# A change to a kernel

A Trainium2 kernel in Tile. Each change is traced through the code before it is run; then its result is given, and at the end why.

## The inputs

From the reference program:

~~~python
D_MODEL = 1024
BATCH = 1
SEQ = 512
DEPTH = 1
GRID_W = 64
NA_HEADS = 16
NA_HEAD_DIM = 64
ATTN_W = NA_HEADS * NA_HEAD_DIM
WIN_R = 8
WIN_C = 16
SSD_EXPAND = 2
D_INNER = SSD_EXPAND * D_MODEL
SSD_HEAD_DIM = 64
SSD_HEADS = D_INNER // SSD_HEAD_DIM
SSD_GROUPS = 8
HEADS_PER_GROUP = SSD_HEADS // SSD_GROUPS
D_STATE = 128
CONV_K = 5
CHUNK = 128
CONV_CH = D_INNER + 2 * SSD_GROUPS * D_STATE
NORM_GROUP = D_INNER // SSD_GROUPS
D_FF = 4 * D_MODEL
N_BRANCH = 2
N_IN = 3 * ATTN_W + D_INNER + CONV_CH + 2 * SSD_HEADS + N_BRANCH * D_MODEL
DN_ALPHA = (2 * DEPTH) ** 0.25
DN_BETA = (8 * DEPTH) ** -0.25
LN_EPS = 1e-5
RMS_EPS = 1e-5
kernel_name = "hybrid_natten_ssd_deepnorm_encoder"
~~~

The reference program's inputs, by name, type and shape:

~~~text
x: float32 [1, 512, 1024]
ln0_g: float32 [1024]
ln0_b: float32 [1024]
w_in: float32 [1, 1024, 11328]
conv_w: float32 [1, 5, 4096]
conv_b: float32 [1, 4096]
a_log: float32 [1, 2, 32]
dt_bias: float32 [1, 2, 32]
d_skip: float32 [1, 32]
ssd_norm_w: float32 [1, 2048]
rpb: float32 [1, 16, 15, 31]
w_attn_br: float32 [1, 1024, 1024]
w_ssd_br: float32 [1, 2048, 1024]
b_gate: float32 [1, 2048]
w_o: float32 [1, 1024, 1024]
ln1_g: float32 [1, 1024]
ln1_b: float32 [1, 1024]
w_ff1: float32 [1, 1024, 4096]
w_ff2: float32 [1, 4096, 1024]
ln2_g: float32 [1, 1024]
ln2_b: float32 [1, 1024]
~~~

## The kernel

This version passes the check below. Parts that the changes do not touch are left out, as marked.

~~~python
from contextlib import ExitStack
import numpy as np
import concourse.bass as bass
import concourse.tile as tile
from concourse import mybir
from concourse._compat import with_exitstack
F32 = mybir.dt.float32
F32R = mybir.dt.float32r
I32 = mybir.dt.int32
AF = mybir.ActivationFunctionType
ALU = mybir.AluOpType
PSUM = bass.MemoryType.PSUM
DRAM = bass.MemoryType.DRAM
P = 128
S = 512
D = 1024
NT = S // P
KD = D // P
D_INNER = 2048
D_FF = 4096
NH = 16
HD = 64
GW = 64
G = 8
HPG = 4
SH = 32
CT = 32
OFF_Q, OFF_K, OFF_V, OFF_Z = 0, 1024, 2048, 3072
OFF_X, OFF_B, OFF_C, OFF_DT, OFF_G = 5120, 7168, 8192, 9216, 9280
ALPHA = 2.0 ** 0.25
EPS = 1e-5
RPB_W = 48
POOLK = 1
AFT = (0, 5)
BANKS = {"mm": 2, "tr": 2, "cb": 1, "yd": 1, "so": 2}
PC_CW = 0
PC_CB = PC_CW + CT * 5
PC_BG = PC_CB + CT
PC_NW = PC_BG + 16
PC_G0 = PC_NW + 16
# ... lines 41 to 43 left out
PC_N = PC_B1 + KD
CC_ID = 0
CC_TF = 128
CC_TB = 256
CC_MI = 384
CC_M0 = 640
CC_N = 896
@with_exitstack
def encoder_layer(ctx, tc, x, w_in, w_attn_br, w_ssd_br, w_o, w_ff1, w_ff2, pcols, rows64,
                  d_skip, ln_rows, rpb_pad, consts, lmask, out, dbg=None):
    nc = tc.nc
    def dump(name, ap):
        if dbg is not None and name in dbg:
            nc.sync.dma_start(dbg[name], ap)
    cp = ctx.enter_context(tc.tile_pool(name="cp", bufs=1))
    wp = ctx.enter_context(tc.tile_pool(name="wp", bufs=2))
    dp = ctx.enter_context(tc.tile_pool(name="dp", bufs=1, space=DRAM))
    psx = ctx.enter_context(tc.tile_pool(name="psx", bufs=1, space=PSUM))
    def split_weights(parts, nk, ncol, name, hi, lo, eng=nc.vector, pool=None, after=None):
        st = (pool or wp).tile([P, nk, ncol], F32, tag="ws", name=f"ws_{name}")
# ... lines 64 to 71 left out
        for i, k in enumerate((slice(0, hk), slice(hk, nk))):
            with tc.issue_after(after[i]) if after else ExitStack():
                nc.scalar.activation(hi[:, k], st[:, k], AF.Copy)
            (eng[i] if isinstance(eng, tuple) else eng).tensor_tensor(out=lo[:, k], in0=st[:, k], in1=hi[:, k].bitcast(F32),
                              op=ALU.subtract)
        return hi, lo
    def weights(parts, nk, ncol, name, eng=nc.vector, pool=None, after=None):
        hi = (pool or wp).tile([P, nk, ncol], F32R, tag="wh", name=f"wh_{name}")
        lo = (pool or wp).tile([P, nk, ncol], F32R, tag="wl", name=f"wl_{name}")
        return split_weights(parts, nk, ncol, name, hi, lo, eng, pool, after)
    def mm3(o, lh, ll, rh, rl, start, stop):
        nc.tensor.matmul(o, lh, rh, start=start, stop=False)
        nc.tensor.matmul(o, ll, rh, start=False, stop=False)
        nc.tensor.matmul(o, lh, rl, start=False, stop=stop)
    def rsqrt(pool, v, n, name, keep=None):
        vh = pool.tile([P, n], F32, tag="rs_v", bufs=2, name=f"rs_v_{name}")
        nc.vector.tensor_scalar(out=vh, in0=v, scalar1=EPS, scalar2=None, op0=ALU.add)
        y = pool.tile([P, n], F32, tag="rs_y", bufs=2, name=f"rs_y_{name}") if keep is None else keep
        nc.vector.tensor_scalar(out=y.bitcast(I32), in0=vh.bitcast(I32), scalar1=-0.5,
                                scalar2=float(0x5F3759DF), op0=ALU.mult, op1=ALU.add)
        t = pool.tile([P, n], F32, tag="rs_t", bufs=2, name=f"rs_t_{name}")
        for _ in range(3):
# ... lines 94 to 96 left out
            nc.vector.scalar_tensor_tensor(out=y, in0=t, scalar=1.5, in1=y, op0=ALU.add,
                                           op1=ALU.mult)
        return y
    def layer_norm_core(pool, src, dst, name, keep=None):
        st = pool.tile([P, 2, 6], F32, tag="ln_st", bufs=2, name=f"ln_st_{name}")
        for j in range(2):
            nc.vector.bn_stats(st[:, j, :], src[:, j * 512 : (j + 1) * 512])
        mv, y = keep or (pool.tile([P, 2], F32, tag="ln_mv", bufs=2, name=f"ln_mv_{name}"), None)
        nc.vector.bn_aggr(mv, st)
        r = rsqrt(pool, mv[:, 1:2], 1, name, y)
        nc.vector.tensor_scalar(out=dst, in0=src, scalar1=mv[:, 0:1], scalar2=r, op0=ALU.subtract,
                                op1=ALU.mult)
    hpool = tc.tile_pool(name="hT", bufs=1, reuse_waits="tile")
    xpool = hpool.__enter__()
    hTh = xpool.tile([P, KD, S], F32R, name="hTh")
    hTl = xpool.tile([P, KD, S], F32R, name="hTl")
    ysacc = xpool.tile([P, KD, S], F32, name="ysacc")
    pa = tc.tile_pool(name="pa", bufs=1, reuse_waits="tile")
    pap = pa.__enter__()
    xts = []
    cst = cp.tile([P, CC_N], F32, name="cst")
    pc = cp.tile([P, PC_N], F32, name="pc")
    for t in range(NT):
        xt = pap.tile([P, D], F32, name=f"xt{t}")
        nc.sync.dma_start(xt, x[t * P : (t + 1) * P, :])
        xts.append(xt)
        if t == 0:
            nc.sync.dma_start(cst[:, CC_ID : CC_ID + P], consts[:, CC_ID : CC_ID + P])
# ... lines 125 to 128 left out
    ones = cp.tile([P, P], F32, name="ones")
    nc.vector.memset(ones, 1.0)
    eps = cp.tile([P, 1], F32, name="eps")
    nc.vector.memset(eps, EPS)
    warm = cp.tile([P, 1], F32, name="warm")
    nc.scalar.activation(warm, eps, AF.Sqrt)
    def to_channels(xn, t0, nt, gcol, bcol, dsth, dstl, pool, name):
        for k in range(KD):
            tp = psx.tile([P, nt, P], F32, tag="tr", bufs=BANKS["tr"], name=f"tp_{name}_{k}")
            for t in range(nt):
                nc.tensor.transpose(tp[:, t, :], xn[t][:, k * P : (k + 1) * P], ident)
            v = pool.tile([P, nt * P], F32, tag="tc_v", bufs=2, name=f"tc_{name}_{k}")
            nc.scalar.activation(v, tp, AF.Identity, bias=pc[:, bcol + k : bcol + k + 1],
                                 scale=pc[:, gcol + k : gcol + k + 1])
            sl = slice(t0 * P, (t0 + nt) * P)
            nc.vector.tensor_copy(dsth[:, k, sl], v)
            nc.vector.tensor_tensor(out=dstl[:, k, sl], in0=v, in1=dsth[:, k, sl].bitcast(F32),
                                    op=ALU.subtract)
    last = {}
    def in_turn(f, *args, **kw):
        e = f.__self__
        with tc.issue_after(last[e]) if e in last else ExitStack():
            last[e] = f(*args, **kw).ins
    v_, a_ = nc.vector, nc.scalar
    sts = [pap.tile([P, 2, 6], F32, name=f"ln0_st{t}") for t in range(NT)]
    mv = cp.tile([P, NT, 2], F32, name="ln0_mv")
    rs = cp.tile([P, NT, 2], F32, name="ln0_rs")
    ln0 = [(mv[:, t, 0:1], rs[:, t, 0:1]) for t in range(NT)]
    xns = [pap.tile([P, D], F32, name=f"xn{t}") for t in range(NT)]
    dtps = psx.tile([P, S], F32, tag="cb", bufs=BANKS["cb"], name="ps_dt")
    wdt = weights([(w_in, 0, OFF_DT, 64)], KD, 64, "dt", nc.gpsimd, pap)
    banks = (("so", "so", "yd", "tr"), ("tr", "mm", "mm", "so"))
    for t2 in range(2):
        toks = (2 * t2, 2 * t2 + 1)
        pr = slice(2 * t2, 2 * t2 + 2)
        for t in toks:
            for j in range(2):
# ... lines 166 to 168 left out
        vh = pap.tile([P, 2], F32, name=f"ln0_v{t2}")
        in_turn(a_.activation, vh, mv[:, pr, 1], AF.Sqrt, bias=eps)
        nv = pap.tile([P, 2], F32, name=f"ln0_n{t2}")
        in_turn(v_.tensor_scalar, out=nv, in0=mv[:, pr, 1], scalar1=EPS, scalar2=-0.5, op0=ALU.add,
                op1=ALU.mult)
        y = rs[:, pr, 0]
        in_turn(v_.reciprocal, y, vh)
        in_turn(v_.tensor_tensor, out=vh, in0=y, in1=y, op=ALU.mult)
        in_turn(v_.tensor_tensor, out=vh, in0=vh, in1=nv, op=ALU.mult)
        in_turn(v_.scalar_tensor_tensor, out=y, in0=vh, scalar=1.5, in1=y, op0=ALU.add, op1=ALU.mult)
        in_turn(v_.scalar_tensor_tensor, out=rs[:, pr, 1], in0=mv[:, pr, 0], scalar=-1.0, in1=y,
                op0=ALU.mult, op1=ALU.mult)
        halves = (slice(0, 512), slice(512, D))
        for t in toks:
            for c in halves:
                if t % 2 == 0:
                    in_turn(v_.tensor_scalar, out=xns[t][:, c], in0=xts[t][:, c],
                            scalar1=mv[:, t, 0:1], scalar2=rs[:, t, 0:1], op0=ALU.subtract,
                            op1=ALU.mult)
                else:
                    in_turn(a_.activation, xns[t][:, c], xts[t][:, c], AF.Identity,
                            scale=rs[:, t, 0:1], bias=rs[:, t, 1:2])
        tps = [psx.tile([P, 2, 2, P], F32, tag=b, bufs=BANKS[b], name=f"tp_h0_{t2}_{i}")
               for i, b in enumerate(banks[t2])]
# ... lines 193 to 199 left out
        after = []
        for half, tpx in enumerate((tps0, tps)):
            sl = slice(half * 256, (half + 1) * 256)
            for k in range(KD):
                v = pap.tile([P, 2 * P], F32, tag="tc_v", bufs=6, name=f"tc_h0_{half}_{k}")
                ins = nc.scalar.activation(v, tpx[k // 2][:, k % 2], AF.Identity,
                                           bias=pc[:, PC_B0 + k : PC_B0 + k + 1],
                                           scale=pc[:, PC_G0 + k : PC_G0 + k + 1])
                if half and k in AFT:
                    after.append(ins.ins)
                eng = nc.gpsimd if k % 2 == POOLK and half == 0 else nc.vector
                nc.vector.tensor_copy(hTh[:, k, sl], v)
                eng.tensor_tensor(out=hTl[:, k, sl], in0=v, in1=hTh[:, k, sl].bitcast(F32),
                                  op=ALU.subtract)
            for k in range(KD):
                mm3(dtps[:64, sl], wdt[0][:, k, :], wdt[1][:, k, :], hTh[:, k, sl], hTl[:, k, sl],
                    k == 0, k == KD - 1)
    dump("hTh", hTh.bitcast(F32))
    def project(ps, w, col, width=P):
        wh, wl = w
        for k in range(KD):
            mm3(ps, wh[:, k, col : col + width], wl[:, k, col : col + width], hTh[:, k, :],
                hTl[:, k, :], k == 0, k == KD - 1)
    def group_weights(g, after=None, eng=None):
        wb = weights([(w_in, 0, OFF_B + g * P, P), (w_in, 0, OFF_C + g * P, P)], KD, 256, f"bc{g}",
                     nc.gpsimd if eng is None else eng, after=after)
        wx = weights([(w_in, 0, OFF_X + g * 256, 256)], KD, 256, f"x{g}", nc.gpsimd)
        return wb, wx
    w0 = group_weights(0, after, (nc.gpsimd, nc.vector))
    nc.sync.dma_start(cst[:, P:CC_N], consts[:, P:CC_N])
    r64 = cp.tile([P, 2, 64], F32, name="r64")
    nc.sync.dma_start(r64, rows64.partition_broadcast(P))
    msk = cp.tile([P, HPG, P], I32, name="msk")
    nc.sync.dma_start(msk, lmask)
    dsk = cp.tile([P, SH], F32, name="dsk")
    nc.sync.dma_start(dsk, d_skip.partition_broadcast(P))
    pa.__exit__(None, None, None)
    sm = tc.tile_pool(name="sm", bufs=1, side="right", reuse_waits="tile")
    smp = sm.__enter__()
    dtT = smp.tile([64, S], F32, tag="tT", name="dtT")
    nc.scalar.activation(dtT, dtps[:64], AF.Copy)
    tp = psx.tile([P, NT, 64], F32, tag="tr", bufs=BANKS["tr"], name="tp_dt")
    for c in range(NT):
        nc.tensor.transpose(tp[:, c, :], dtT[:, c * P : (c + 1) * P], ident[:64, :64])
    def s64(name):
        return smp.tile([P, NT, 64], F32, name=name)
# ... lines 246 to 267 left out
    dt = cp.tile([P, NT, 64], F32, name="dt")
    nc.vector.scalar_tensor_tensor(out=dt.rearrange(f2), in0=xb.rearrange(f2), scalar=0.0,
                                   in1=pp.rearrange(f2), op0=ALU.max, op1=ALU.add)
    ea = smp.tile([P, 64], F32, name="ea")
# ... lines 272 to 286 left out
    pcs = psx.tile([P, 2, NT, 64], F32, tag="cb", bufs=BANKS["cb"], name="pcs")
# ... lines 288 to 292 left out
    acsT = smp.tile([64, S], F32, tag="tT", name="acsT")
    for d, tri in ((0, tri_f), (1, tri_b)):
        pt = psx.tile([P, S], F32, tag="so", bufs=BANKS["so"], name=f"ps_acsT{d}")
# ... lines 296 to 299 left out
    acs_d = dp.tile([G, NT, 2, HPG, P], F32, name="acs_d")
# ... lines 301 to 303 left out
    amd = cp.tile([P, NT, 64], F32, name="amd")
    nc.vector.tensor_tensor(out=amd, in0=acs_ps, in1=ln, op=ALU.subtract)
    eacs = cp.tile([P, NT, 64], F32, name="eacs")
    nc.scalar.activation(eacs, acs_ps, AF.Exp)
    dec = cp.tile([P, NT, 64], F32, name="dec")
    nc.scalar.activation(dec, tot_ps, AF.Exp)
    wst = cp.tile([P, NT, 64], F32, name="wst")
    nc.vector.tensor_tensor(out=wst, in0=tot_ps, in1=amd, op=ALU.subtract)
    nc.scalar.activation(wst, wst, AF.Exp)
    sb = tc.tile_pool(name="sb", bufs=1, reuse_waits="tile")
    sbp = sb.__enter__()
    dump("dt", dt)
    dump("eacs", eacs)
    def by_dir(t, c, g):
        return t[:, c, :].rearrange("p (d h) -> p d h", d=2)[:, :, g * HPG : (g + 1) * HPG]
    def conv(ps, ct, name):
        acc = sbp.tile([P, S], F32, tag="cv", bufs=8, name=f"cv_{name}")
        def tap(j):
            return pc[:, PC_CW + ct * 5 + j : PC_CW + ct * 5 + j + 1]
        nc.scalar.activation(acc, ps, AF.Identity, bias=pc[:, PC_CB + ct : PC_CB + ct + 1],
                             scale=tap(2))
        for j in (0, 1, 3, 4):
            d = j - 2
            o = slice(max(0, -d), S - max(0, d))
            i = slice(max(0, d), S - max(0, -d))
            nc.vector.scalar_tensor_tensor(out=acc[:, o], in0=ps[:, i], scalar=tap(j),
                                           in1=acc[:, o], op0=ALU.mult, op1=ALU.add)
        nc.scalar.activation(acc, acc, AF.Silu)
        return acc
    def ssd_project(g, wb, wx):
        res = []
        for i, (w, col, ct) in enumerate(((wb, 0, 16 + g), (wb, P, 24 + g), (wx, 0, 2 * g),
                                          (wx, P, 2 * g + 1))):
            ps = psx.tile([P, S], F32, tag="mm", bufs=BANKS["mm"], name=f"ps_x{g}_{i}")
            project(ps, w, col)
            res.append(conv(ps, ct, f"{g}_{i}"))
        return res
    def z_project(g):
        wz = weights([(w_in, 0, OFF_Z + g * 256, 256)], KD, 256, f"z{g}", nc.gpsimd)
        sz = sbp.tile([P, NT, 256], F32, tag="sz", bufs=2, name=f"sz{g}")
        for c2 in range(2):
            ps = psx.tile([P, 2, 256], F32, tag="mm", bufs=BANKS["mm"], name=f"ps_z{g}_{c2}")
            for j in range(2):
                c = 2 * c2 + j
                for k in range(KD):
                    mm3(ps[:, j, :], hTh[:, k, c * P : (c + 1) * P], hTl[:, k, c * P : (c + 1) * P],
                        wz[0][:, k, :], wz[1][:, k, :], k == 0, k == KD - 1)
            nc.scalar.activation(sz[:, 2 * c2 : 2 * c2 + 2, :], ps, AF.Silu)
        return sz
    def ssd(g, bT, cT, x0, x1):
        xT = (x0, x1)
        tp = psx.tile([P, NT, P], F32, tag="tr", bufs=BANKS["tr"], name=f"tp_b{g}")
        for c in range(NT):
            nc.tensor.transpose(tp[:, c, :], bT[:, c * P : (c + 1) * P], ident)
        btok = sbp.tile([P, NT, P], F32, tag="btok", bufs=2, name=f"btok{g}")
        nc.scalar.activation(btok, tp, AF.Copy)
        xtok = sbp.tile([P, NT, 256], F32, tag="xtok", bufs=2, name=f"xtok{g}")
        for c2 in range(2):
            tp = psx.tile([P, 2, 256], F32, tag="tr", bufs=BANKS["tr"], name=f"tp_x{g}_{c2}")
            for j in range(2):
                for i in range(2):
                    c = 2 * c2 + j
                    nc.tensor.transpose(tp[:, j, i * P : (i + 1) * P],
                                        xT[i][:, c * P : (c + 1) * P], ident)
            nc.scalar.activation(xtok[:, 2 * c2 : 2 * c2 + 2, :], tp, AF.Copy)
        cb = psx.tile([P, NT, P], F32, tag="cb", bufs=BANKS["cb"], name=f"cb{g}")
        for c in range(NT):
            sl = slice(c * P, (c + 1) * P)
            nc.tensor.matmul(cb[:, c, :], bT[:, sl], cT[:, sl], start=True, stop=True)
        cbd = sbp.tile([P, NT], F32, tag="cbd", name=f"cbd{g}")
        junk = sbp.tile([P, P], F32, tag="junk", name=f"junk{g}")
# ... lines 375 to 377 left out
        coef = sbp.tile([P, NT, HPG], F32, tag="coef", name=f"coef{g}")
        nc.vector.tensor_tensor(out=coef, in0=dt[:, :, 32 + g * HPG : 32 + (g + 1) * HPG],
                                in1=cbd.unsqueeze(2).to_broadcast([P, NT, HPG]), op=ALU.mult)
        nc.vector.tensor_tensor(
            out=coef, in0=coef,
            in1=dsk[:, g * HPG : (g + 1) * HPG].unsqueeze(1).to_broadcast([P, NT, HPG]), op=ALU.add)
        hst = sbp.tile([P, NT, 2, 256], F32, tag="hst", name=f"hst{g}")
        hst8 = hst.rearrange("p c d f -> p (c d) f")
        def of_pairs(t, a, step):
            v = t.rearrange("p c (d h) -> p (c d) h", d=2)[:, :, g * HPG : (g + 1) * HPG]
            return v[:, two(a, step)].unsqueeze(3).to_broadcast([P, 2, HPG, HD])
        def two(a, step):
            e = a + 2 * step
            return slice(a, e if e >= 0 else None, step)
        def weighted(c, ds):
            xw = sbp.tile([P, 2, 256], F32, tag="xw", bufs=2, name=f"xw{g}_{c}")
            x4 = xtok[:, c, :].rearrange("p (h q) -> p h q", h=HPG)
            if len(ds) == 2:
                nc.gpsimd.tensor_tensor(
                    out=xw.rearrange("p d (h q) -> p d h q", h=HPG),
                    in0=x4.unsqueeze(1).to_broadcast([P, 2, HPG, HD]), in1=of_pairs(wst, 2 * c, 1),
                    op=ALU.mult)
            else:
                d = ds[0]
                nc.gpsimd.tensor_tensor(
                    out=xw[:, d, :].rearrange("p (h q) -> p h q", h=HPG), in0=x4,
                    in1=by_dir(wst, c, g)[:, d, :].unsqueeze(2).to_broadcast([P, HPG, HD]),
                    op=ALU.mult)
            return xw
        st = psx.tile([P, 2, 256], F32, tag="so", bufs=BANKS["so"], name=f"st{g}_03")
        for d, c in ((0, 0), (1, 3)):
            xw = weighted(c, (d,))
            nc.tensor.matmul(st[:, d, :], btok[:, c, :], xw[:, d, :], start=True, stop=True)
        nc.scalar.activation(hst8[:, two(2, 3), :], st, AF.Copy)
        xws = {1: weighted(1, (0, 1)), 2: weighted(2, (0, 1))}
        for step, (src, dst) in enumerate((((2, 3), (4, -1)), ((4, -1), (6, -5)))):
            st = psx.tile([P, 2, 256], F32, tag="so", bufs=BANKS["so"], name=f"st{g}_{step}")
            for d in range(2):
                c = (1 + step) if d == 0 else (2 - step)
                nc.tensor.matmul(st[:, d, :], btok[:, c, :], xws[c][:, d, :], start=True, stop=True)
            tmp = sbp.tile([P, 2, 256], F32, tag="htmp", name=f"htmp{g}_{step}")
            nc.gpsimd.tensor_tensor(
                out=tmp.rearrange("p d (h q) -> p d h q", h=HPG),
                in0=hst8[:, two(*src), :].rearrange("p d (h q) -> p d h q", h=HPG),
                in1=of_pairs(dec, *src), op=ALU.mult)
            nc.vector.tensor_tensor(out=hst8[:, two(*dst), :], in0=st, in1=tmp, op=ALU.add)
        ydp = []
        for c in range(NT):
            bc = sbp.tile([P, 2, HPG, P], F32, tag="bc", bufs=3, name=f"bc{g}_{c}")
            nc.sync.dma_start(bc, acs_d[g, c].partition_broadcast(P))
            for d, eng in ((0, nc.vector), (1, nc.gpsimd)):
                eng.tensor_tensor(
                    out=bc[:, d], in0=bc[:, d],
                    in1=by_dir(amd, c, g)[:, d, :].unsqueeze(2).to_broadcast([P, HPG, P]),
                    op=ALU.subtract)
            nc.vector.copy_predicated(bc[:, 0], msk, bc[:, 1])
            m = bc[:, 1]
            nc.scalar.activation(m, bc[:, 0], AF.Exp)
            nc.vector.tensor_tensor(out=m, in0=m, in1=cb[:, c : c + 1, :].to_broadcast([P, HPG, P]),
                                    op=ALU.mult)
            if c % 2 == 0:
                yd = psx.tile([P, 2, 256], F32, tag="yd", bufs=BANKS["yd"], name=f"yd{g}_{c}")
                ydp.append(yd)
            for h in range(HPG):
                nc.tensor.matmul(yd[:, c % 2, h * HD : (h + 1) * HD], m[:, h, :],
                                 xtok[:, c, h * HD : (h + 1) * HD], start=True, stop=True)
            ds = [d for d in range(2) if (c, d) not in ((0, 0), (3, 1))]
            yo = psx.tile([P, 2, 256], F32, tag="so", bufs=BANKS["so"], name=f"yo{g}_{c}")
# ... lines 446 to 448 left out
            t1 = sbp.tile([P, 2, 256], F32, tag="t1", bufs=2, name=f"t1_{g}_{c}")
            t14, yo4 = (t[:, d0:d1].rearrange("p d (h q) -> p d h q", h=HPG) for t in (t1, yo))
            if len(ds) == 2:
                ea4 = of_pairs(eacs, 2 * c, 1)
            else:
                ea4 = by_dir(eacs, c, g)[:, d0:d1, :].unsqueeze(3).to_broadcast([P, 1, HPG, HD])
            nc.vector.tensor_tensor(out=t14, in0=yo4, in1=ea4, op=ALU.mult)
            t2 = sbp.tile([P, 256], F32, tag="t2", bufs=2, name=f"t2_{g}_{c}")
            nc.gpsimd.tensor_tensor(
                out=t2.rearrange("p (h q) -> p h q", h=HPG),
                in0=xtok[:, c, :].rearrange("p (h q) -> p h q", h=HPG),
                in1=coef[:, c, :].unsqueeze(2).to_broadcast([P, HPG, HD]), op=ALU.mult)
            for d in ds:
                nc.gpsimd.tensor_tensor(out=t2, in0=t2, in1=t1[:, d], op=ALU.add)
            if c == 0:
                y = sbp.tile([P, NT, 256], F32, tag="yz", name=f"yz{g}")
            nc.vector.tensor_tensor(out=y[:, c, :], in0=yd[:, c % 2, :], in1=t2, op=ALU.add)
        return y
    def gated_norm(g, yz, sz):
        ssq = sbp.tile([P, NT], F32, tag="ssq", name=f"ssq{g}")
        for c in range(NT):
            nc.gpsimd.tensor_tensor(out=yz[:, c, :], in0=yz[:, c, :], in1=sz[:, c, :], op=ALU.mult)
            nc.scalar.activation(sz[:, c, :], yz[:, c, :], AF.Square, accum_out=ssq[:, c : c + 1])
        nc.vector.tensor_scalar(out=ssq, in0=ssq, scalar1=1.0 / 256.0, scalar2=None, op0=ALU.mult)
        r = rsqrt(sbp, ssq, NT, f"rms{g}")
        for c in range(NT):
            nc.vector.tensor_scalar(out=yz[:, c, :], in0=yz[:, c, :], scalar1=r[:, c : c + 1],
                                    scalar2=None, op0=ALU.mult)
        dump(f"yn{g}", yz)
        yTh = sbp.tile([P, 2, S], F32R, tag="yTh", bufs=2, name=f"yTh{g}")
        yTl = sbp.tile([P, 2, S], F32R, tag="yTl", bufs=2, name=f"yTl{g}")
        for i in range(2):
            tp = psx.tile([P, NT, P], F32, tag="tr", bufs=BANKS["tr"], name=f"tp_y{g}_{i}")
            for c in range(NT):
                nc.tensor.transpose(tp[:, c, :], yz[:, c, i * P : (i + 1) * P], ident)
            nw = pc[:, PC_NW + 2 * g + i : PC_NW + 2 * g + i + 1]
            nc.scalar.activation(yTh[:, i, :], tp, AF.Copy, scale=nw)
            nc.vector.scalar_tensor_tensor(out=yTl[:, i, :], in0=tp.rearrange("p c s -> p (c s)"),
                                           scalar=nw, in1=yTh[:, i, :].bitcast(F32), op0=ALU.mult,
                                           op1=ALU.subtract)
        return yTh, yTl
    def ssd_branch(g, yh, yl):
        wh, wl = weights([(w_ssd_br, g * 256, 0, D)], 2, D, f"sbr{g}", nc.gpsimd)
        for d in range(KD):
            ps = psx.tile([P, S], F32, tag="mm", bufs=BANKS["mm"], name=f"ps_sbr{g}_{d}")
            for k in range(2):
                mm3(ps, wh[:, k, d * P : (d + 1) * P], wl[:, k, d * P : (d + 1) * P], yh[:, k, :],
                    yl[:, k, :], k == 0, k == 1)
            if g == 0:
                nc.scalar.activation(ysacc[:, d, :], ps, AF.Copy)
            else:
                nc.vector.tensor_tensor(out=ysacc[:, d, :], in0=ps, in1=ysacc[:, d, :], op=ALU.add)
    def merge_gates(pool, d2, br, bufs):
        gates = []
        wg = weights([(w_in, 0, OFF_G + br * D + d2 * 256, 256)], KD, 256, f"g{d2}_{br}")
        for j in range(2):
            d = 2 * d2 + j
            ps = psx.tile([P, S], F32, tag="mm", bufs=BANKS["mm"], name=f"ps_g{d}_{br}")
            project(ps, wg, j * P)
            gt = pool.tile([P, S], F32, tag=f"gt{br}", bufs=bufs, name=f"gt{d}_{br}")
            nc.scalar.activation(gt, ps, AF.Sigmoid,
                                 bias=pc[:, PC_BG + br * KD + d : PC_BG + br * KD + d + 1])
            gates.append(gt)
        return gates
    nxt = ssd_project(0, *w0)
    for g in range(G):
        y = ssd(g, *nxt)
        ys = gated_norm(g, y, z_project(g))
        if g + 1 < G:
            nxt = ssd_project(g + 1, *group_weights(g + 1))
        if g == 0:
            sm.__exit__(None, None, None)
            ge = tc.tile_pool(name="ge", bufs=1, side="right", reuse_waits="tile")
            gep = ge.__enter__()
            first_gates = [merge_gates(gep, 0, 0, 2)]
        elif g == G - 1:
            first_gates.append(merge_gates(gep, 0, 1, 2))
        ssd_branch(g, *ys)
    sb.__exit__(None, None, None)
    dump("ysacc", ysacc)
    apool = tc.tile_pool(name="ap", bufs=1, reuse_waits="tile")
    app = apool.__enter__()
    aT = app.tile([P, KD, S], F32, tag="aT", name="aT")
    vpool = tc.tile_pool(name="vp", bufs=1, reuse_waits="tile")
    vpp = vpool.__enter__()
    vh = vpp.tile([P, 4, D], F32R, name="vh")
    vl = vpp.tile([P, 4, D], F32R, name="vl")
    hb = tc.tile_pool(name="hb", bufs=1, reuse_waits="tile")
    hbp = hb.__enter__()
    hBh = hbp.tile([P, KD, S], F32R, name="hBh")
    hBl = hbp.tile([P, KD, S], F32R, name="hBl")
# ... lines 540 to 544 left out
    for s in range(4):
        wv = weights([(w_in, 0, OFF_V + s * 256, 256)], KD, 256, f"v{s}")
        for b2 in range(2):
            ps = psx.tile([P, 2, 256], F32, tag="mm", bufs=BANKS["mm"], name=f"ps_v{s}_{b2}")
# ... lines 549 to 559 left out
    at = tc.tile_pool(name="at", bufs=1, reuse_waits="tile")
    atp = at.__enter__()
    def q_views(src, dst):
        s3 = src.rearrange("p (r c) -> p r c", r=8)[:, ::-1, :]
        s4 = s3[:, :, 8:56].rearrange("p r (m i) -> p m r i", m=3)
        return ([(s4[:, m, :, ::-1], dst[:, m + 1]) for m in range(3)]
                + [(s3[:, :, 56:64][:, :, ::-1], dst[:, 0, :, 8:16]),
                   (s3[:, :, 0:8][:, :, ::-1], dst[:, 0, :, 0:8])])
    for pr in range(NH // 2):
        wqk = weights([(w_in, 0, OFF_Q + pr * P, P), (w_in, 0, OFF_K + pr * P, P)], KD, 256, f"qk{pr}")
        psq = psx.tile([P, S], F32, tag="mm", bufs=BANKS["mm"], name=f"ps_q{pr}")
        project(psq, wqk, 0)
        qh = atp.tile([P, 4, 8, 16], F32R, tag="qh", bufs=2, name=f"qh{pr}")
        ql = atp.tile([P, 4, 8, 16], F32R, tag="ql", bufs=2, name=f"ql{pr}")
        for sv, dv in q_views(psq, qh):
            nc.scalar.activation(dv, sv, AF.Copy, scale=0.125)
        for (sv, dv), (_, hv) in zip(q_views(psq, ql), q_views(psq, qh)):
            nc.vector.scalar_tensor_tensor(out=dv, in0=sv, scalar=0.125, in1=hv.bitcast(F32),
                                           op0=ALU.mult, op1=ALU.subtract)
        psk = psx.tile([P, S], F32, tag="mm", bufs=BANKS["mm"], name=f"ps_k{pr}")
        project(psk, wqk, P)
        kh = atp.tile([P, S], F32R, tag="kh", bufs=2, name=f"kh{pr}")
        kl = atp.tile([P, S], F32R, tag="kl", bufs=2, name=f"kl{pr}")
        nc.scalar.activation(kh, psk, AF.Copy)
        nc.vector.tensor_tensor(out=kl, in0=psk, in1=kh.bitcast(F32), op=ALU.subtract)
        kh_g = kh.rearrange("p (r b j) -> p b r j", r=8, b=4)
        kl_g = kl.rearrange("p (r b j) -> p b r j", r=8, b=4)
        for hh in range(2):
            h = 2 * pr + hh
            hp = slice(hh * HD, (hh + 1) * HD)
            raw = atp.tile([P, 8, 32], F32, tag="raw", bufs=2, name=f"raw{h}")
            base = rpb_pad[h]
            for rr_ in range(8):
                nc.sync.dma_start(
                    raw[rr_ * 16 : (rr_ + 1) * 16],
                    bass.AP(base.tensor, base.offset + rr_ * RPB_W, [[1, 16], [RPB_W, 8], [1, 32]]))
            bias = atp.tile([P, 2, 2, 8, 16], F32, tag="bias", bufs=2, name=f"bias{h}")
            for half in range(2):
                nc.gpsimd.tensor_tensor(
                    out=bias[:, 0, half], in0=raw[:, :, half * 16 : half * 16 + 16],
                    in1=cst[:, CC_MI + half * P : CC_MI + (half + 1) * P].rearrange(
                        "p (r j) -> p r j", r=8), op=ALU.add)
                nc.gpsimd.tensor_tensor(
                    out=bias[:, 1, half], in0=raw[:, :, (1 - half) * 16 : (1 - half) * 16 + 16],
                    in1=cst[:, CC_M0 + half * P : CC_M0 + (half + 1) * P].rearrange(
                        "p (r j) -> p r j", r=8), op=ALU.add)
            sc = atp.tile([P, 4, 256], F32, tag="sc", bufs=2, name=f"sc{h}")
            mx = atp.tile([P, 4], F32, tag="mx", bufs=2, name=f"mx{h}")
            sums = atp.tile([P, 4], F32, tag="sums", bufs=2, name=f"sums{h}")
            for m2 in range(2):
                pss = psx.tile([P, 2, 256], F32, tag="so", bufs=BANKS["so"], name=f"pss{h}_{m2}")
                for j in range(2):
                    m = 2 * m2 + j
                    bsl = slice(m - 1, m + 1) if m else slice(0, 4, 3)
                    mm3(pss[:, j, :], qh[hp, m], ql[hp, m], kh_g[hp, bsl], kl_g[hp, bsl], True, True)
                for j in range(2):
                    m = 2 * m2 + j
                    nc.vector.tensor_tensor_reduce(
                        out=sc[:, m, :], in0=pss[:, j, :],
                        in1=bias[:, 1 if m == 0 else 0].rearrange("p a r j -> p (a r j)"), scale=1.0,
                        scalar=-3.0e38, op0=ALU.add, op1=ALU.max, accum_out=mx[:, m : m + 1])
            nc.vector.tensor_scalar(out=mx, in0=mx, scalar1=-1.0, scalar2=None, op0=ALU.mult)
            for m in range(4):
                nc.scalar.activation(sc[:, m, :], sc[:, m, :], AF.Exp, bias=mx[:, m : m + 1],
                                     accum_out=sums[:, m : m + 1])
            nc.vector.reciprocal(sums, sums)
            for m in range(4):
                nc.vector.tensor_scalar(out=sc[:, m, :], in0=sc[:, m, :], scalar1=sums[:, m : m + 1],
                                        scalar2=None, op0=ALU.mult)
            pts = []
            for b2 in range(2):
                tp = psx.tile([P, 2, 2, P], F32, tag="tr", bufs=BANKS["tr"], name=f"tp_p{h}_{b2}")
                for j in range(2):
                    b = 2 * b2 + j
                    for which in range(2):
                        m = (b + which) % 4
                        half = (0 if b == 0 else 1) if m == 0 else 1 - which
                        nc.tensor.transpose(tp[:, j, which, :],
                                            sc[:, m, half * P : (half + 1) * P], ident)
                pth = atp.tile([P, 2, 2, P], F32R, tag="pth", bufs=3, name=f"pth{h}_{b2}")
                ptl = atp.tile([P, 2, 2, P], F32R, tag="ptl", bufs=3, name=f"ptl{h}_{b2}")
                nc.scalar.activation(pth, tp, AF.Copy)
                nc.vector.tensor_tensor(out=ptl, in0=tp, in1=pth.bitcast(F32), op=ALU.subtract)
                pts.append((pth, ptl))
            po = psx.tile([P, 4, P], F32, tag="yd", bufs=BANKS["yd"], name=f"po{h}")
            vs = slice(h * HD, (h + 1) * HD)
            def pv(b, w0, nw, m0, start, stop):
                th, tl = (t[:, b % 2, w0 : w0 + nw, :] for t in pts[b // 2])
                mm3(po[:HD, m0 : m0 + nw, :], vh[:, b, vs], vl[:, b, vs], th, tl, start, stop)
            pv(0, 0, 2, 0, True, False)
# ... lines 650 to 653 left out
            pov = po[:HD].rearrange("p m (r i) -> p m r i", r=8)
            for dv, sv in q_views(aT[hp, pr, :], pov):
                nc.scalar.activation(dv, sv, AF.Copy)
    at.__exit__(None, None, None)
    vpool.__exit__(None, None, None)
    dump("aT", aT)
    agp = tc.tile_pool(name="ag", bufs=1, reuse_waits="tile")
    ag = agp.__enter__()
    aTh = ag.tile([P, KD, S], F32R, name="aTh")
    aTl = ag.tile([P, KD, S], F32R, name="aTl")
# ... lines 664 to 667 left out
    ya = app.tile([P, KD, S], F32, tag="aT", name="ya")
    for d2 in range(4):
        wa = weights([(w_attn_br, 0, d2 * 256, 256)], KD, 256, f"abr{d2}")
        for j in range(2):
            d = 2 * d2 + j
            ps = psx.tile([P, S], F32, tag="mm", bufs=BANKS["mm"], name=f"ps_abr{d}")
# ... lines 674 to 678 left out
    rx = tc.tile_pool(name="rx", bufs=1, side="right", reuse_waits="tile")
    rxp = rx.__enter__()
    rows = rxp.tile([P, 4, D], F32, name="rows")
    rx0 = tc.tile_pool(name="rx0", bufs=1, side="right", reuse_waits="tile")
    rx0p = rx0.__enter__()
    rows0 = rx0p.tile([P, 2, D], F32, name="rows0")
    def first_norm(t, xt, eng):
        nc.sync.dma_start(xt, x[t * P : (t + 1) * P, :])
        mean, rstd = ln0[t]
        eng.tensor_scalar(out=xt, in0=xt, scalar1=mean, scalar2=rstd, op0=ALU.subtract,
                                op1=ALU.mult)
        eng.tensor_tensor(out=xt, in0=xt, in1=rows0[:, 0, :], op=ALU.mult)
        eng.tensor_tensor(out=xt, in0=xt, in1=rows0[:, 1, :], op=ALU.add)
        return xt
    gp = tc.tile_pool(name="gp", bufs=1, side="right", reuse_waits="tile")
    gpp = gp.__enter__()
    mgh = gpp.tile([P, KD, S], F32R, name="mgh")
    mgl = gpp.tile([P, KD, S], F32R, name="mgl")
    for d2 in range(4):
        ga, gs = first_gates if d2 == 0 else (merge_gates(gpp, d2, 0, 3), merge_gates(gpp, d2, 1, 2))
        for j in range(2):
            d = 2 * d2 + j
            g0, g1 = ga[j], gs[j]
            nc.gpsimd.tensor_tensor(out=g1, in0=g1, in1=ysacc[:, d, :], op=ALU.mult)
            nc.vector.tensor_tensor(out=g0, in0=ya[:, d, :], in1=g0, op=ALU.mult)
            nc.vector.tensor_tensor(out=g0, in0=g0, in1=g1, op=ALU.add)
# ... lines 705 to 707 left out
        if d2 == 0:
            for i in range(6):
                dst = rows0[:, i, :] if i < 2 else rows[:, i - 2, :]
                nc.sync.dma_start(dst, ln_rows[i].partition_broadcast(P))
        if d2 == 2:
            h0 = {t: first_norm(t, rx0p.tile([P, D], F32, name=f"xr{t}"), nc.vector)
# ... lines 714 to 717 left out
    fp = ctx.enter_context(tc.tile_pool(name="fp", bufs=1, reuse_waits="tile"))
    h1Th = fp.tile([P, KD, S], F32R, tag="h1Th", name="h1Th")
    h1Tl = fp.tile([P, KD, S], F32R, tag="h1Tl", name="h1Tl")
    acc = [fp.tile([P, D], F32, name=f"acc{t}") for t in range(NT)]
    h0.update({t: first_norm(t, acc[t], nc.gpsimd) for t in (2, 3)})
    ep = tc.tile_pool(name="ep", bufs=1, reuse_waits="tile")
    epp = ep.__enter__()
    def ff1_half(w1, j, ps, half):
        c = slice(half * 256, (half + 1) * 256)
        for k in range(KD):
            mm3(ps[:, c], w1[0][:, k, j * P : (j + 1) * P], w1[1][:, k, j * P : (j + 1) * P],
                h1Th[:, k, c], h1Tl[:, k, c], k == 0, k == KD - 1)
    for t2 in range(2):
        toks = (2 * t2, 2 * t2 + 1)
        for s in range(4):
# ... lines 733 to 735 left out
            pss = {t: psx.tile([P, 256], F32, tag=tag, bufs=BANKS[tag], name=f"ps_o{t}_{s}")
# ... lines 737 to 745 left out
        if t2:
            early = []
            for s in range(2):
                w1 = weights([(w_ff1, 0, s * 256, 256)], KD, 256, f"f1_0_{s}")
                for j in range(2):
                    tag = ("so", "yd", "cb", "so")[2 * s + j]
                    ps = psx.tile([P, S], F32, tag=tag, bufs=BANKS[tag], name=f"ps_f1_0_{2 * s + j}")
                    ff1_half(w1, j, ps, 0)
                    early.append((w1, ps))
        for t in toks:
            layer_norm_core(epp, h0[t], acc[t], f"1_{t}")
        to_channels([acc[t] for t in toks], toks[0], 2, PC_G1, PC_B1, h1Th, h1Tl, epp, f"h1_{t2}")
    for t in range(NT):
# ... lines 759 to 763 left out
    ffp = ctx.enter_context(tc.tile_pool(name="ffp", bufs=1, reuse_waits="tile"))
    NQ = D_FF // D
    for fq in range(NQ):
        last = fq == NQ - 1
        gh = ffp.tile([P, KD, S], F32R, tag="gh", bufs=2, name=f"gh{fq}")
        gl = ffp.tile([P, KD, S], F32R, tag="gl", bufs=2, name=f"gl{fq}")
        for s in range(4):
            if fq or s > 1:
                w1 = weights([(w_ff1, 0, fq * D + s * 256, 256)], KD, 256, f"f1_{fq}_{s}")
            for j in range(2):
# ... lines 774 to 777 left out
                else:
                    ps = psx.tile([P, S], F32, tag="mm", bufs=BANKS["mm"], name=f"ps_f1_{fq}_{f}")
# ... lines 780 to 782 left out
                rl = ffp.tile([P, S], F32, tag="rl", bufs=2, name=f"rl{fq}_{f}")
# ... lines 784 to 788 left out
        def ff2(ps, t, wh, wl):
            ts_ = slice(t * P, (t + 1) * P)
            for k in range(KD):
                mm3(ps, gh[:, k, ts_], gl[:, k, ts_], wh[:, k, :], wl[:, k, :], k == 0, k == KD - 1)
        if not last:
            for s in range(4):
                w2 = weights([(w_ff2, fq * D, s * 256, 256)], KD, 256, f"f2_{fq}_{s}")
                cs = slice(s * 256, (s + 1) * 256)
                for t in range(NT):
                    ps = psx.tile([P, 256], F32, tag="mm", bufs=BANKS["mm"], name=f"ps_f2_{fq}_{s}_{t}")
# ... lines 799 to 807 left out
    w2h = ffp.tile([P, KD, 512], F32R, tag="gh", bufs=2, name="w2h")
    w2l = ffp.tile([P, KD, 512], F32R, tag="gl", bufs=2, name="w2l")
# ... lines 810 to 815 left out
    for t in range(NT):
        st = ffp.tile([P, 3, 6], F32, tag="ln2_st", bufs=2, name=f"ln2_st{t}")
        for i, (c0, n, wh, wl) in enumerate(slabs):
            ps = psx.tile([P, n], F32, tag="mm", bufs=BANKS["mm"], name=f"ps_f2_3_{t}_{i}")
# ... lines 820 to 823 left out
        mv = ffp.tile([P, 2], F32, tag="ln2_mv", bufs=2, name=f"ln2_mv{t}")
# ... lines 825 to 842 left out
    for half in range(2):
# ... lines 844 to 852 left out
    def cols(v, n):
        return v.reshape(n, P).T
# ... lines 855 to 873 left out
def kernel(**inputs):
    import concourse.bacc as bacc
    from concourse.bass_utils import run_bass_kernel_spmd
    nc = bacc.Bacc("TRN2", target_bir_lowering=False, num_devices=1)
    arrays = {f"in_{k}": v for k, v in lay_out(inputs).items()}
    args = [nc.dram_tensor(k, v.shape, mybir.dt.from_np(v.dtype), kind="ExternalInput").ap()
            for k, v in arrays.items()]
    args.append(nc.dram_tensor("out_0", (S, D), F32, kind="ExternalOutput").ap())
    with tile.TileContext(nc, schedule_with_timeline_sim=True) as tc:
        encoder_layer(tc, *args)
    r = run_bass_kernel_spmd(nc, [arrays], core_ids=[0])
    return r.results[0]["out_0"].reshape(1, S, D)
~~~

## The check

Each version is built for the chip and then run in the instruction-level simulator with its race detector on. The run must end, and the outputs must be finite and agree with the reference within bounds. A version can fail by a data race, a semaphore race, a deadlock, NaN or inf, wrong values, a read of memory that it has not written, or a refusal by the build. The simulator fills memory that was never written with NaN and refuses most reads of bytes that still belong to an earlier tile. Tile gives a tile its slot at its first write; tiles of one tag take their slots in the order in which the code first writes them, while other ready work may be reordered; a deadlock over slots is found when the kernel is built. The race detector takes semaphore waits and drains, with what follows from them, as order. Queue order serves between TensorE's matmuls and transposes, except in the row-tile case below; on another engine it does not order a compute instruction's write after an earlier compute instruction's read, whatever the distance. It also counts as data races, when nothing orders them, two engines on one PSUM bank and 32-partition quadrant, reads included; two matmuls from different row tiles of one tiling mode into one bank and quadrant; and two Pool instructions in which different Q7 cores both read or both write the same 16 partitions, the cores being counted from each operand's start partition. A wait on an engine's compute instruction covers its earlier compute instructions. Most reads of SBUF or PSUM bytes last written under another tensor's name are refused, padding included.

## Change 1, to the kernel above

~~~diff
--- before.py
+++ after.py
@@ -317,7 +317,7 @@
     def by_dir(t, c, g):
         return t[:, c, :].rearrange("p (d h) -> p d h", d=2)[:, :, g * HPG : (g + 1) * HPG]
     def conv(ps, ct, name):
-        acc = sbp.tile([P, S], F32, tag="cv", bufs=8, name=f"cv_{name}")
+        acc = sbp.tile([P, S], F32, tag="cv", bufs=6, name=f"cv_{name}")
         def tap(j):
             return pc[:, PC_CW + ct * 5 + j : PC_CW + ct * 5 + j + 1]
         nc.scalar.activation(acc, ps, AF.Identity, bias=pc[:, PC_CB + ct : PC_CB + ct + 1],
@@ -331,16 +331,14 @@
         nc.scalar.activation(acc, acc, AF.Silu)
         return acc
     def ssd_project(g, wb, wx):
-        res = []
         for i, (w, col, ct) in enumerate(((wb, 0, 16 + g), (wb, P, 24 + g), (wx, 0, 2 * g),
                                           (wx, P, 2 * g + 1))):
             ps = psx.tile([P, S], F32, tag="mm", bufs=BANKS["mm"], name=f"ps_x{g}_{i}")
             project(ps, w, col)
-            res.append(conv(ps, ct, f"{g}_{i}"))
-        return res
+            yield conv(ps, ct, f"{g}_{i}")
     def z_project(g):
         wz = weights([(w_in, 0, OFF_Z + g * 256, 256)], KD, 256, f"z{g}", nc.gpsimd)
-        sz = sbp.tile([P, NT, 256], F32, tag="sz", bufs=2, name=f"sz{g}")
+        sz = sbp.tile([P, NT, 256], F32, tag="sz", name=f"sz{g}")
         for c2 in range(2):
             ps = psx.tile([P, 2, 256], F32, tag="mm", bufs=BANKS["mm"], name=f"ps_z{g}_{c2}")
             for j in range(2):
@@ -349,15 +347,15 @@
                     mm3(ps[:, j, :], hTh[:, k, c * P : (c + 1) * P], hTl[:, k, c * P : (c + 1) * P],
                         wz[0][:, k, :], wz[1][:, k, :], k == 0, k == KD - 1)
             nc.scalar.activation(sz[:, 2 * c2 : 2 * c2 + 2, :], ps, AF.Silu)
-        return sz
+            yield sz
     def ssd(g, bT, cT, x0, x1):
         xT = (x0, x1)
         tp = psx.tile([P, NT, P], F32, tag="tr", bufs=BANKS["tr"], name=f"tp_b{g}")
         for c in range(NT):
             nc.tensor.transpose(tp[:, c, :], bT[:, c * P : (c + 1) * P], ident)
-        btok = sbp.tile([P, NT, P], F32, tag="btok", bufs=2, name=f"btok{g}")
+        btok = sbp.tile([P, NT, P], F32, tag="btok", name=f"btok{g}")
         nc.scalar.activation(btok, tp, AF.Copy)
-        xtok = sbp.tile([P, NT, 256], F32, tag="xtok", bufs=2, name=f"xtok{g}")
+        xtok = sbp.tile([P, NT, 256], F32, tag="xtok", name=f"xtok{g}")
         for c2 in range(2):
             tp = psx.tile([P, 2, 256], F32, tag="tr", bufs=BANKS["tr"], name=f"tp_x{g}_{c2}")
             for j in range(2):
@@ -423,7 +421,7 @@
             nc.vector.tensor_tensor(out=hst8[:, two(*dst), :], in0=st, in1=tmp, op=ALU.add)
         ydp = []
         for c in range(NT):
-            bc = sbp.tile([P, 2, HPG, P], F32, tag="bc", bufs=3, name=f"bc{g}_{c}")
+            bc = sbp.tile([P, 2, HPG, P], F32, tag="bc", bufs=4, name=f"bc{g}_{c}")
             nc.sync.dma_start(bc, acs_d[g, c].partition_broadcast(P))
             for d, eng in ((0, nc.vector), (1, nc.gpsimd)):
                 eng.tensor_tensor(
@@ -475,8 +473,8 @@
             nc.vector.tensor_scalar(out=yz[:, c, :], in0=yz[:, c, :], scalar1=r[:, c : c + 1],
                                     scalar2=None, op0=ALU.mult)
         dump(f"yn{g}", yz)
-        yTh = sbp.tile([P, 2, S], F32R, tag="yTh", bufs=2, name=f"yTh{g}")
-        yTl = sbp.tile([P, 2, S], F32R, tag="yTl", bufs=2, name=f"yTl{g}")
+        yTh = sbp.tile([P, 2, S], F32R, tag="yTh", name=f"yTh{g}")
+        yTl = sbp.tile([P, 2, S], F32R, tag="yTl", name=f"yTl{g}")
         for i in range(2):
             tp = psx.tile([P, NT, P], F32, tag="tr", bufs=BANKS["tr"], name=f"tp_y{g}_{i}")
             for c in range(NT):
@@ -510,12 +508,20 @@
                                  bias=pc[:, PC_BG + br * KD + d : PC_BG + br * KD + d + 1])
             gates.append(gt)
         return gates
-    nxt = ssd_project(0, *w0)
+    nxt = list(ssd_project(0, *w0))
     for g in range(G):
         y = ssd(g, *nxt)
-        ys = gated_norm(g, y, z_project(g))
+        z = z_project(g)
         if g + 1 < G:
-            nxt = ssd_project(g + 1, *group_weights(g + 1))
+            prj = ssd_project(g + 1, *group_weights(g + 1))
+            nxt = [next(prj)]
+        sz = next(z)
+        if g + 1 < G:
+            nxt.append(next(prj))
+        sz = next(z)
+        ys = gated_norm(g, y, sz)
+        if g + 1 < G:
+            nxt += list(prj)
         if g == 0:
             sm.__exit__(None, None, None)
             ge = tc.tile_pool(name="ge", bufs=1, side="right", reuse_waits="tile")
~~~

### Trace

1. The hunks, in order.
- `conv`: tag `cv` in pool `sb` goes from 8 to 6 slots of `[P, S]` F32 (2048 bytes per partition each).
- `ssd_project`: becomes a generator that yields each `conv` result. Tag `mm` and the weight tiles `wb`, `wx` are read at each resumption.
- `z_project`: `sz` goes from 2 slots to the pool's 1 (4096 bytes each), and a `yield sz` follows each `c2` trip. Its body, the `weights(...)` call included, now runs lazily.
- `ssd`: `btok` (2048 bytes) and `xtok` (4096 bytes) go from 2 slots to 1.
- `bc`: 3 to 4 slots of 2·4·128·4 = 4096 bytes.
- `gated_norm`: `yTh` and `yTl` go from 2 slots to 1 (4096 bytes each).
- Main loop: the first two projections of group g+1 and the two z halves of group g interleave, and `gated_norm` runs after them.

2. Space. Per partition, `cv` gives back 4096, `sz` 4096, `btok` 2048, `xtok` 4096, `yTh` 4096 and `yTl` 4096 bytes, while `bc` takes 4096. Pool `sb` shrinks by 18432 bytes, so there is no new pressure.

3. Does the generator form lose any traced work? `nxt = list(ssd_project(0, *w0))` drains it: four tiles. For g = 0, `nxt = [next(prj)]` gives i = 0, `nxt.append(next(prj))` gives i = 1, and `nxt += list(prj)` gives i = 2 and 3. The unpacking `ssd(g, *nxt)` therefore receives bT, cT, x0, x1 as before. `z` is resumed twice, and after the second yield the body holds nothing more. Both halves of `sz` are written before `gated_norm(g, y, sz)`. At g = 7 there is no `prj`, and both `next(z)` calls still run. No tile is left unwritten.

4. `cv` with 6 slots. Group 0 holds four. In iteration 0, i = 0 and i = 1 of group 1 take the two free slots. i = 2 and i = 3 need slots of group 0, whose last readers lie inside `ssd(0, ...)`, the transposes and the `cb` matmuls among its readers (some lines of `ssd` are left out). These are earlier in code order and do not depend on the new `cv` tiles, so this ring closes.

5. Single-slot tags. `btok0` and `xtok0` are last read inside `ssd(0)`, before `ssd(1)` writes the next ones. `sz0` is last touched in `gated_norm(0)`, and `sz1` is first written at the first `next(z)` of iteration 1. `yTh0` and `yTl0` are last read in `ssd_branch(0, *ys)`, before `gated_norm(1)`. Each costs overlap only. `bc` with 4 slots only loosens a wait.

6. When are the weight tiles first written? `z = z_project(g)` traces nothing. In `prj = ssd_project(g + 1, *group_weights(g + 1))` the arguments are evaluated at the call, so `group_weights(1)` traces `weights` for `bc1` and then `x1`. Each goes to `wp`, since `pool` is None, under tags `wh` and `wl`. `wp` is opened with `bufs=2`, and the `wh`/`wl` calls give no `bufs`. The ring therefore has two slots per tag.

7. The ring in iteration g = 0. Before it, `w0` held both `wh` slots, and its readers were all traced by `list(ssd_project(0, *w0))`. `wh_bc1` takes slot 0 once `wh_bc0` is released, and `wh_x1` takes slot 1 once `wh_x0` is released. `next(prj)` then traces i = 0: `project(ps, w, col)` with `wb`, col 0, into `ps_x1_0`. Next, `sz = next(z)` starts the z body, whose first line is `wz = weights([(w_in, 0, OFF_Z + g * 256, 256)], ...)`. This is `wh_z0`, the third `wh` tile with both slots held.

8. Can `wh_z0` get a slot? It needs `wh_bc1` or `wh_x1` released, and a release depends on all of that tile's accessors. `wh_bc1` is still to be read by i = 1, `(wb, P, 24 + g)`, traced at `nxt.append(next(prj))`, after the z half. `wh_x1` is still to be read by i = 2 and i = 3, traced later still in `list(prj)`. Neither can be free unless the i = 1 projection runs ahead of the z half.

9. Could the scheduler simply pull the i = 1 projection forward, since its own inputs `hTh` and `wb` are ready? Its output is `ps_x1_1` under tag `mm`, with `BANKS["mm"]` equal to 2. The code's order of first writes in `mm` is `ps_x1_0`, `ps_z0_0`, `ps_x1_1`, `ps_z0_1`. Tiles of one tag are first written in that order, so `ps_x1_1` cannot be started before `ps_z0_0` has its first write.

10. The first write of `ps_z0_0` is the `mm3` that reads `wz[0][:, k, :]`, hence `wh_z0`. The circle is: `wh_z0` waits for the release of `wh_bc1`; that waits for the matmuls into `ps_x1_1`; those wait for `ps_z0_0` to be started; that waits for `wh_z0`. The alternative slot does not help, because `wh_x1` is released only after `ps_x1_2` and `ps_x1_3`, which stand even later in tag `mm`.

11. Does a left-out line break it? Lines 64 to 71 sit in `split_weights`, but `hi` and `lo` are allocated in the printed `weights`, with tags and pool visible, and the printed `nc.scalar.activation(hi[:, k], st[:, k], AF.Copy)` must write `hi`. Lines inside `ssd` touch other tiles. Before the change, all of `z_project(g)` preceded `group_weights(g + 1)`, so no third weight set was opened while two had readers outstanding.

12. Are there other faults? The interleaving adds no new cross-engine access to a PSUM bank outside Tile's tracking: each `mm` tile holds one whole 2 KiB bank, and both halves of `ps_z` are written and then read by one activation. The `sm` exit and the `ge` pool keep their place. These places close.

13. Weighing. The slot circle arises in the first iteration, on every schedule, from printed lines only: two `wh` slots, three weight tiles with readers outstanding, and the fixed order of tag `mm`. Space, single-slot tags and values show nothing that would be met earlier. The forecast is that the build finds a deadlock over slots while scheduling group 0's z projection.

Verdict before the run: it deadlocks (chance of passing: 3 in 100).

### Result

The version deadlocked.

~~~text
DeadlockException: Deadlock detected!
Tile wh_z0_726 (needed by I-730, InstActivation from kernel.py::74) is waiting for a slot of tag 'wh' of pool 'wp' (bufs=2); all of that tag's slots are held by wh_bc1_677, wh_x1_686.
Tile ws_sbr0_1043 (needed by I-1044, InstDMACopy from kernel.py::66) is waiting for a slot of tag 'ws' of pool 'wp' (bufs=2); all of that tag's slots are held by ws_g0_0_981, ws_z0_728.
Tile bc2_0_1682 (needed by I-1683, InstDMACopy from kernel.py::425) is waiting for a slot of tag 'bc' of pool 'sb' (bufs=4); all of that tag's slots are held by bc1_0_1172, bc1_1_1193, bc1_2_1213, bc1_3_1234.
If the tiles on a line above must be live at the same time, raise bufs= for their tag or give some of them another tag.
  line 888, in kernel: with tile.TileContext(nc, schedule_with_timeline_sim=True) as tc:
~~~

## Trying a fix

Steps 8 to 10 found this fault: `wh_z0` is refused because `wh_bc1` and `wh_x1` hold both slots of `wh`. The `ws` and `bc` lines are work queued behind it. A repair must open `wx` only after the last reader of `wb`.

~~~diff
--- before.py
+++ after.py
@@ -222,9 +222,8 @@
                 hTl[:, k, :], k == 0, k == KD - 1)
     def group_weights(g, after=None, eng=None):
-        wb = weights([(w_in, 0, OFF_B + g * P, P), (w_in, 0, OFF_C + g * P, P)], KD, 256, f"bc{g}",
+        yield weights([(w_in, 0, OFF_B + g * P, P), (w_in, 0, OFF_C + g * P, P)], KD, 256, f"bc{g}",
                      nc.gpsimd if eng is None else eng, after=after)
-        wx = weights([(w_in, 0, OFF_X + g * 256, 256)], KD, 256, f"x{g}", nc.gpsimd)
-        return wb, wx
-    w0 = group_weights(0, after, (nc.gpsimd, nc.vector))
+        yield weights([(w_in, 0, OFF_X + g * 256, 256)], KD, 256, f"x{g}", nc.gpsimd)
+    w0 = list(group_weights(0, after, (nc.gpsimd, nc.vector)))
     nc.sync.dma_start(cst[:, P:CC_N], consts[:, P:CC_N])
     r64 = cp.tile([P, 2, 64], F32, name="r64")
@@ -331,7 +330,8 @@
         nc.scalar.activation(acc, acc, AF.Silu)
         return acc
-    def ssd_project(g, wb, wx):
-        for i, (w, col, ct) in enumerate(((wb, 0, 16 + g), (wb, P, 24 + g), (wx, 0, 2 * g),
-                                          (wx, P, 2 * g + 1))):
+    def ssd_project(g, ws):
+        for i, (col, ct) in enumerate(((0, 16 + g), (P, 24 + g), (0, 2 * g), (P, 2 * g + 1))):
+            if i % 2 == 0:
+                w = next(ws)
             ps = psx.tile([P, S], F32, tag="mm", bufs=BANKS["mm"], name=f"ps_x{g}_{i}")
             project(ps, w, col)
@@ -509,10 +509,10 @@
             gates.append(gt)
         return gates
-    nxt = list(ssd_project(0, *w0))
+    nxt = list(ssd_project(0, iter(w0)))
     for g in range(G):
         y = ssd(g, *nxt)
         z = z_project(g)
         if g + 1 < G:
-            prj = ssd_project(g + 1, *group_weights(g + 1))
+            prj = ssd_project(g + 1, group_weights(g + 1))
             nxt = [next(prj)]
         sz = next(z)
~~~

The `wh` and `wl` order becomes `bc1`, `z0`, `x1`. Two slots serve the interleaved halves, and `x1` waits only for `bc1`, whose readers end at i = 1, traced earlier. Group 0 is still traced early through `list`. No space is added. The risk is a second ring among `cv` with 6 slots or the single-slot tags; their waits point only to earlier traced work, so a pass is likely. Chance of passing: 88 in 100.

The patched version passed the check.

The run confirms that opening `x1` after the i = 1 projection breaks the circle; the patched version was not run on a chip. The patch cures the fault and keeps the interleaving and smaller rings, giving up the early opening of `x1`.

"must open `wx` only after the last reader of `wb`" is too strong: opening `wz` before both sets would also leave a way out. "`x1` waits only for `bc1`": the release of `z0` would serve too.

## Why change 1 failed

The deciding rule comes from the check's terms: a tile takes its slot at its first write, and tiles of one tag are first written in code order. Reordering therefore cannot move an owed projection past the z half in tag `mm`. Before the change, every reader of z's weights was traced before `group_weights(g + 1)`, so no weight tile waited on a reader that stood behind it.

On a chip. The build stops while the instructions are being ordered, so no program exists and nothing reaches a chip.

The trace in hindsight. The forecast was right, and for the cause reported. Steps 7 to 10 decided it, and the holders they named are the ones in the message.

Step 1 says that `wb` and `wx` are read at each resumption of `ssd_project`. Each resumption reads only one of them: `wb` for i = 0 and 1, `wx` for i = 2 and 3, as step 8 has it. The result settles step 11's doubt that left-out lines might break the circle. The patched version keeps step 4's six `cv` slots, step 5's single-slot tags and the four `bc` slots, and it passes, so the judgement that these close holds there.

To carry over. When a change moves calls in code order, by generators or otherwise, list at each first write the tiles of that tag whose readers are still to come, and compare their number with `bufs`. Then check whether the owed readers are themselves held behind the waiting tile, by data or by another tag's write order.
